# A change to a kernel

A Trainium2 kernel in Tile. Each change is traced through the code before it is run; then its result is given, and at the end why.

## The inputs

From the reference program:

~~~python
D_MODEL = 1024
BATCH = 1
SEQ = 256
DEPTH = 2
N_MIXERS = 2
N_RWKV_LAYERS = (DEPTH + N_MIXERS - 1) // N_MIXERS
N_DIFF_LAYERS = DEPTH // N_MIXERS
NORM_EPS = 1e-6
RW_HEAD = 64
RW_HEADS = D_MODEL // RW_HEAD
RW_WIDTH = RW_HEADS * RW_HEAD
RW_N_PROJ = 4
RW_N_MIX = 6
DECAY_LORA = max(32, int(round(1.8 * D_MODEL ** 0.5 / 32)) * 32)
ICLR_LORA = max(32, int(round(1.8 * D_MODEL ** 0.5 / 32)) * 32)
GN_EPS = 64e-5
DA_HEADS = 8
DA_QK_DIM = D_MODEL // DA_HEADS // 2
DA_V_DIM = 2 * DA_QK_DIM
DA_WIDTH = DA_HEADS * DA_V_DIM
DA_SUBLN_EPS = 1e-5
ROPE_THETA = 10000.0
Q_BLOCK = 128
PLE_DIM = 256
N_A_LAYERS = DEPTH // 2
N_B_LAYERS = DEPTH - N_A_LAYERS
D_FF = 2816
FFN_HALF = 0.5
SSM_EXPAND = 2
SSM_D_INNER = SSM_EXPAND * D_MODEL
SSM_HEAD_DIM = 64
SSM_HEADS = SSM_D_INNER // SSM_HEAD_DIM
SSM_GROUPS = 4
SSM_STATE = 128
SSM_CONV = 4
SSM_CHUNK = 256
SSM_CONV_DIM = SSM_D_INNER + 2 * SSM_GROUPS * SSM_STATE
SSM_IN_DIM = SSM_D_INNER + SSM_CONV_DIM + SSM_HEADS
def setup_inputs(seed=0):
    out = dict(first_inputs(seed))
    for name, value in second_inputs(seed + 1).items():
        if name != "x":
            out[name + "_2"] = value
    return out
def setup_inputs(seed=0):
    import zlib
    import numpy as np
    out = dict(_drawn_inputs(seed))
    spreads = {}
    factors = {'rw_w1': 8.0,
     'rw_w2': 8.0,
     'rw_k_k': 2.859,
     'rw_ln_b': 4.516,
     'da_lq1': 5.737,
     'da_lk1': 8.0,
     'da_lq2': 4.596,
     'da_lk2': 7.792,
     'pe_norm': 3.29,
     'ssm_conv_b_2': 5.06,
     'kv_norm_2': 5.269,
     'k_norm_2': 8.0,
     'attn_norm_2': 8.0,
     'q_norm_2': 8.0,
     'sinks_2': 36.324}
    for name, (base, spread) in spreads.items():
        noise = np.random.default_rng([zlib.crc32(name.encode()), seed]).standard_normal(out[name].shape)
        drawn = base * np.exp(spread * noise) if base else spread * noise
        out[name] = __import__('jax').numpy.asarray(drawn.astype(out[name].dtype))
    for name, factor in factors.items():
        out[name] = (out[name] * factor).astype(out[name].dtype)
    return out
~~~

## The kernel

This version passes the check below. Parts that the changes do not touch are left out, as marked.

~~~python
import math
from contextlib import contextmanager
import concourse.bass as bass
import concourse.tile as tile
from concourse import mybir
from concourse._compat import with_exitstack
F32 = mybir.dt.float32
F32R = mybir.dt.float32r
F16 = mybir.dt.float16
BF16 = mybir.dt.bfloat16
AF = mybir.ActivationFunctionType
ALU = mybir.AluOpType
AX = mybir.AxisListType
PSUM = bass.MemoryType.PSUM
DRAM = bass.MemoryType.DRAM
P = 128
D = 1024
NEG = -1.0e30
NREF = 1
BANKS = {}
DT0 = 0
SO = "c0 x0 x1 x2 z0 p0 x3 z2 z1 p1 z3 a4 p2 a8 p3"
SR = 20, 26, 11, 10
QW, QS, QT = (4, 6), 6, 4
FR, KW = 6, 4
SW1, SW2 = (17, 13), (25, 12)
SH, ST = 5, (0, 9, 24, 33)
FH, FG, FP, OP = 70, (30, 2), 50, (6, 0, 4, 6)
WB = {}
LAM0 = 0.8 - 0.6 * math.exp(-0.3)
C_ID, C_TRI, C_TRIS, C_CAUS, C_COS, C_SIN, C_KEEP, C_LEV, C_OH, C_END = 0, 128, 256, 384, 512, 640, 768, 768, 1664, 2048
# ... lines 32 to 62 left out
def weave(*gens):
    gens = list(gens)
    while gens:
        for g in list(gens):
            try:
                next(g)
            except StopIteration:
                gens.remove(g)
def take(gen, n):
    for _ in range(n):
        next(gen)
        yield
def chain(*gens):
    for g in gens:
        yield from g
def par(*gens):
    gens = list(gens)
    while gens:
        for g in list(gens):
            try:
                next(g)
            except StopIteration:
                gens.remove(g)
        yield
def spread(n, m, gen):
    at = 0
    for i in range(m):
        while at * m < (i + 1) * n:
            at += 1
            if next(gen, gen) is gen:
                return
        yield
    yield from gen
def spaced(n, *gens):
    for g in gens:
        yield from g
        for _ in range(n):
            yield
def when(cond, gen):
    while not cond():
        yield
    yield from gen
def after(n, gen):
    for _ in range(n):
        yield
    yield from gen
class Net:
    def __init__(self, ctx, tc, I, out, cst, dbg=None):
        self.tc, self.nc, self.I, self.out = tc, tc.nc, I, out
        self.dbg = dbg or {}
        nc = tc.nc
        self.V, self.A, self.T, self.G = nc.vector, nc.scalar, nc.tensor, nc.gpsimd
        self.uid, self.at = 0, None
        en = lambda name, bufs, **k: ctx.enter_context(tc.tile_pool(name=name, bufs=bufs, **k))
        self.cp = en("cp", 1)
        self.wp = en("wp", 1)
        self.sp = en("sp", 36)
        self.mp = en("mp", 4)
        self.pp = en("pp", 1, space=PSUM)
        self.dp = en("dp", 1, space=DRAM)
        self.ctx = ctx
        self.prologue(cst)
    def nm(self, s):
        self.uid += 1
        return f"{s}_{self.uid}"
    def s(self, shape=(P, 512), dt=F32):
        return self.sp.tile(list(shape), dt, tag="s", name=self.nm("s"))
    def t16(self, dt=F16):
        return self.st.tile([P, 512], dt, tag="h", name=self.nm("h"), bufs=14)
    def m(self, shape, dt=F32, tag="m", bufs=24):
        pool = self.mp if tag in ("m", "ecc", "bon", "junk") else self.st
        return pool.tile(list(shape), dt, tag=tag, name=self.nm(tag), bufs=bufs)
    @contextmanager
    def stage(self, name):
        self.at = name
        with self.tc.tile_pool(name=name, bufs=1, reuse_waits="tile") as self.st:
            yield self.st
    def c(self, shape, dt=F32, name=None):
        name = self.nm(name or "c")
        return self.cp.tile(list(shape), dt, tag=name, name=name)
    def pm(self):
        n = BANKS.get(self.at, (4, 4))[0]
        return self.pp.tile([P, 512], F32, tag=f"ps{n}", name=self.nm("ps"), bufs=n)
    pt = pq = pm
    def pl(self):
        n = BANKS.get(self.at, (4, 4))[1]
        return self.pp.tile([P, 512], F32, tag=f"pl{n}", name=self.nm("pl"), bufs=n)
    def tt(self, out, a, b, op):
        self.V.tensor_tensor(out=out, in0=a, in1=b, op=op)
    def mul(self, out, a, b):
        self.tt(out, a, b, ALU.mult)
    def add(self, out, a, b):
        self.tt(out, a, b, ALU.add)
    def sub(self, out, a, b):
        self.tt(out, a, b, ALU.subtract)
    def stt(self, out, a, sc, b, op0, op1, **k):
        self.V.scalar_tensor_tensor(out=out, in0=a, scalar=sc, in1=b, op0=op0, op1=op1, **k)
    def ts(self, out, a, s1, op0, s2=None, op1=None):
        if s2 is None:
            self.V.tensor_scalar(out=out, in0=a, scalar1=s1, scalar2=None, op0=op0)
        else:
            self.V.tensor_scalar(out=out, in0=a, scalar1=s1, scalar2=s2, op0=op0, op1=op1)
    def masked(self, out, a, b, least, init=3.0e38):
        self.V.tensor_tensor_reduce(out=out, in0=a, in1=b, scale=-1.0, scalar=init, op0=ALU.add, op1=ALU.min,
                                    accum_out=least)
    def act(self, out, a, f=AF.Copy, **k):
        self.A.activation(out, a, f, **k)
    def mm(self, out, l, r, start=True, stop=True):
        self.T.matmul(out, l, r, start=start, stop=stop)
    def tr(self, out, a):
        self.T.transpose(out, a, self.ident)
    def rsqrt(self, out, a, scale, eps):
        self.ts(out, a, scale, ALU.mult, eps, ALU.add)
        self.G.tensor_tensor(out=out, in0=out, in1=self.mhalf[:, :out.free_size()].rearrange(
            "p (a b) -> p a b", a=out.shape[1]) if len(out.shape) == 3 else self.mhalf[:, :out.shape[1]], op=ALU.pow)
    def bc(self, vec, n):
        return bass.AP(tensor=vec.tensor, offset=vec.offset, ap=[[0, P], [1, n]])
    def row(self, vec, n=512, off=0, tile=None):
        t = tile or self.s()
        self.G.dma_start(t[:, :n], bass.AP(tensor=vec.tensor, offset=vec.offset + off, ap=[[0, P], [1, n]]))
        return t
    def late(self, ins):
        self.tc.keep_in_program_order(ins)
    def prologue(self, cst):
        nc, I = self.nc, self.I
        self.cdram = cst
        base = self.c([P, C_KEEP + 10 * P], F32, "base")
        self.cst = base[:, :C_KEEP]
        nc.scalar.dma_start(self.cst, cst[:, :C_KEEP])
        self.ident = self.cst[:, C_ID:C_ID + P]
        self.tri = self.cst[:, C_TRI:C_TRI + P]
        self.tris = self.cst[:, C_TRIS:C_TRIS + P]
        self.next = None
        self.colt, self.ones, self.mhalf = (base[:, C_KEEP + a * P:C_KEEP + int(b * P)] for a, b in ((0, 3), (3, 4), (4, 4.5)))
        self.vec, at = {}, C_KEEP + 576
        for name in ("da_lq1", "da_lk1", "da_lq2", "da_lk2", "da_subln", "ssm_dt_bias_2", "ssm_a_log_2", "ssm_d_2",
                     "k_norm_2", "q_norm_2", "sinks_2"):
            n = I[name].shape[-1]
            self.vec[name] = base[:, at:at + n]
            at += n
        self.V.memset(self.mhalf, -0.5)
        self.V.memset(self.ones, 1.0)
        self.cols = {}
        self.first_cols(("rw_norm", "rw_mu"), nc.scalar)
    def first_cols(self, names, queue):
        ra, at, c0 = self.s(), 0, len(self.cols) and 56
# ... lines 209 to 219 left out
    def mid_cols(self):
        self.first_cols(("da_norm", "pe_norm", "ffn_norm_2", "ssm_norm_2", "kv_norm_2"), self.G)
    def load_x(self, tile, early=False):
        self.H = {(t, f): tile[:, t * 2 + f] for t in range(2) for f in range(2)}
        for (t, f), h in self.H.items():
            ins = self.nc.sync.dma_start(h, self.I["x"][0, t * P:(t + 1) * P, f * 512:(f + 1) * 512])
            if early and t + f:
                self.late(ins)
    def residual(self):
        self.load_x(self.cp.tile([P, 4, 512], F32, tag="H", name="H"))
    def load_vec(self):
        for name, o in self.vec.items():
            self.nc.sync.dma_start(o, self.bc(self.I[name], o.shape[1]))
    def put_cols(self, rows, n, at):
        ps = self.pt()
        self.T.transpose(ps[:, :n], rows[:n, :P], self.ident[:n, :n])
        self.V.tensor_copy(self.colt[:, at:at + n], ps[:, :n])
    def more_cols(self):
        I = self.I
        rb, rc = self.s(), self.s()
        at = 0
# ... lines 241 to 254 left out
    def col(self, name, j):
        k = self.cols[name] + j
        return self.colt[:, k:k + 1]
    def wload(self, W, k0, kn, n0, nn):
# ... lines 259 to 261 left out
        raw = self.wp.tile(sh, F32, tag=f"wr{nr}", name=self.nm("wr"), bufs=nr)
        hi = self.wp.tile(sh, F32R, tag=f"wh{nh}", name=self.nm("wh"), bufs=nh)
        lo = self.wp.tile(sh, F32R, tag=f"wl{nh}", name=self.nm("wl"), bufs=nh)
        r, h, l = raw[:, :kn, :nn], hi[:, :kn, :nn], lo[:, :kn, :nn]
        ins = self.nc.sync.dma_start(r, src)
        self.nw = getattr(self, "nw", 0) + 1
        if self.nw <= 3:
            self.late(ins)
        self.act(h, r)
        self.sub(l, r, h.bitcast(F32))
        return hi, lo
    def linear(self, *a):
        weave(self.linear_g(*a))
    def linear_g(self, xT, K, W, n0, nn, evac):
        hi, lo = xT
        ps = [self.pl(), self.pl()]
        for k0 in range(0, K, 2):
            kn = min(2, K - k0)
            wh, wl = self.wload(W, k0, kn, n0, nn)
            for t in range(2):
                for j in range(kn):
                    k = k0 + j
                    o = ps[t][:, :nn]
                    xh = hi[k][:, t * P:(t + 1) * P]
                    xl = lo[k][:, t * P:(t + 1) * P]
                    self.mm(o, xh, wh[:, j, :nn], start=(k == 0), stop=False)
                    self.mm(o, xh, wl[:, j, :nn], start=False, stop=False)
                    self.mm(o, xl, wh[:, j, :nn], start=False, stop=(k == K - 1))
                yield
        for t in range(2):
            evac(t, ps[t][:, :nn])
    def linear_cm_g(self, xT, K, W, n0, nn, evac):
        hi, lo = xT
        ps = [self.pl() for _ in range(nn // 256)]
        for k0 in range(0, K, 2):
            wh, wl = self.wload(W, k0, 2, n0, nn)
            for i, o in enumerate(ps):
                for q in range(2):
                    c, w = o[:, q * 256:(q + 1) * 256], slice((i * 2 + q) * P, (i * 2 + q + 1) * P)
                    for j in range(2):
                        k = k0 + j
                        self.mm(c, wh[:, j, w], hi[k], start=(k == 0 and q == 0), stop=False)
                        self.mm(c, wh[:, j, w], lo[k], start=False, stop=False)
                        self.mm(c, wl[:, j, w], hi[k], start=False, stop=(k == K - 1 and q == 1))
                yield
        for i, o in enumerate(ps):
            evac(i, o)
    def linear2_g(self, xT, K, W, n0, evac):
        hi, lo = xT
        ps = self.pl()
        for k0 in range(0, K, 4):
            kn = min(4, K - k0)
            wh, wl = self.wload(W, k0, kn, n0, 256)
            for t in range(2):
                o = ps[:, t * 256:(t + 1) * 256]
                for j in range(kn):
                    k = k0 + j
                    xh = hi[k][:, t * P:(t + 1) * P]
                    xl = lo[k][:, t * P:(t + 1) * P]
                    self.mm(o, xh, wh[:, j, :256], start=(k == 0 and t == 0), stop=False)
                    self.mm(o, xh, wl[:, j, :256], start=False, stop=False)
                    self.mm(o, xl, wh[:, j, :256], start=False, stop=(k == K - 1 and t == 1))
                yield
        evac(ps)
    def splitT(self, src, nk, gains=(None,)):
        outs = [([], []) for _ in gains]
        weave(self.split_g(src, range(0, nk, 2), gains, outs))
        return outs
    def split_g(self, src, ks, gains, outs):
        for k0 in ks:
            ps = self.pt()
            for j in range(2):
                for t in range(2):
                    self.tr(ps[:, j * 256 + t * P:j * 256 + (t + 1) * P], src(t, k0 + j))
            for g, (his, los) in zip(gains, outs):
                hi, lo = self.s((P, 2, 256), F32R), self.s((P, 2, 256), F32R)
                if g is None:
                    v = ps[:].rearrange("p (a b) -> p a b", a=2)
                    self.act(hi[:], v)
                    self.sub(lo[:], v, hi[:].bitcast(F32))
                else:
                    for j in range(2):
                        v = ps[:, j * 256:(j + 1) * 256]
                        self.act(hi[:, j], v, scale=g(k0 + j))
                        self.stt(lo[:, j], v, g(k0 + j), hi[:, j].bitcast(F32), ALU.mult, ALU.subtract)
                for j in range(2):
                    his.append(hi[:, j])
                    los.append(lo[:, j])
            yield
    def ssq(self, f, ss):
        for t in range(2):
            junk = self.m((P, 512), BF16, "junk", 1)
            self.act(junk[:], self.H[t, f], AF.Square, accum_out=ss[:, f, t:t + 1])
    def rstd_of(self, ss, eps=1e-6):
        r = self.m([P, 2])
        self.add(r[:], ss[:, 0], ss[:, 1])
        self.rsqrt(r[:], r[:], 1.0 / D, eps)
        return r
    def rstd(self):
        ss = self.m([P, 2, 2])
        for f in range(2):
            self.ssq(f, ss)
        return self.rstd_of(ss)
    def hsrc(self, t, k):
        return self.H[t, k // 4][:, (k % 4) * P:(k % 4 + 1) * P]
    def begin(self, gains):
        if self.next is None:
            return self.rstd(), self.splitT(self.hsrc, 8, gains)
        n, self.next = self.next, None
        return n
    def finish(self, l0, l1, gains):
        weave(l0)
        if not gains:
            weave(l1)
            return
        ss = self.m([P, 2, 2])
        outs = [([], []) for _ in gains]
        self.ssq(0, ss)
        weave(l1, self.split_g(self.hsrc, (0, 2), gains, outs))
        weave(self.split_g(self.hsrc, (4, 6), gains, outs))
        self.ssq(1, ss)
        self.next = self.rstd_of(ss), outs
    def halves(self, x, K, W, scale=None):
        return [self.linear_g(x, K, W, f * 512, 512, self.resid(f, scale)) for f in range(2)]
    def gain(self, name, off=0):
        return lambda k: self.col(name, off + k)
    def scaled(self, r, f):
        o = self.m([P, 2])
        self.ts(o[:], r[:], f, ALU.mult)
        return o
    def resid(self, f, scale=None):
        def ev(t, ps):
            hh = self.H[t, f]
            if scale is None:
                self.add(hh, ps, hh)
            else:
                self.stt(hh, ps, scale[:, t:t + 1], hh, ALU.mult, ALU.add)
        return ev
    def ffn(self, i, j, nxt, kv=False):
        I = self.I
# ... lines 402 to 406 left out
        def row():
            ps = self.pq()
            for t in range(2):
                self.ts(dg[:, t], self.ident, r[:, t:t + 1], ALU.mult)
                self.mm(ps[:, t * P:(t + 1) * P], self.ones, dg[:, t])
            self.act(R[:], ps[:, :256])
            yield
# ... lines 414 to 418 left out
            def ev1(i, ps):
                v, th = self.s((P, 2, 256)), self.s((P, 2, 256))
                self.mul(v[:], ps[:].rearrange("p (a b) -> p a b", a=2), Rb)
                self.act(th[:], v[:], AF.Tanh, scale=0.5)
                self.stt(v[:], th[:], 1.0, v[:], ALU.add, ALU.mult)
                u.append(v)
            def ev3(i, ps):
                v = u[i]
                self.mul(v[:], ps[:].rearrange("p (a b) -> p a b", a=2), v[:])
                hi, lo = self.s((P, 2, 256), F32R), self.s((P, 2, 256), F32R)
                self.act(hi[:], v[:])
                self.sub(lo[:], v[:], hi[:].bitcast(F32))
                for j in range(2):
                    ghi.append(hi[:, j])
                    glo.append(lo[:, j])
# ... lines 434 to 441 left out
    def ple_proj(self, i):
        I = self.I
# ... lines 444 to 448 left out
        scr = self.pps[i] = self.dp.tile([4, P, 512], F32, tag=f"pp{i}", name=f"pp{i}")
        for g in range(4):
            def ev(ps, g=g):
                o = self.s()
                self.act(o[:], ps[:])
                self.G.dma_start(scr[g], o[:])
# ... lines 455 to 465 left out
        def half(f):
            def ev(t, ps):
                th = self.s()
                self.act(th[:], ps, AF.Tanh, scale=rh[:, t:t + 1])
                self.stt(th[:], th[:], 1.0, pp[t, f][:], ALU.add, ALU.mult)
                hh = self.H[t, f]
                self.stt(hh, th[:], 0.5, hh, ALU.mult, ALU.add)
            return self.linear_g(x, 8, self.I["pe_w_gate"][i], f * 512, 512, ev)
        self.finish(half(0), half(1), nxt)
    def final_norm(self):
        r, xs = self.begin(self.gains("final"))
        ss = self.m([P, 2, 2])
        for f in range(2):
            g = self.row(self.I["final_norm"], 512, f * 512)
            for t in range(2):
                hh = self.H[t, f]
                self.stt(hh, hh, r[:, t:t + 1], g[:], ALU.mult, ALU.mult)
            self.ssq(f, ss)
        r2 = self.rstd_of(ss)
        self.mul(r2[:], r2[:], r[:])
        self.next = r2, xs
    def rwkv(self, nxt):
# ... lines 488 to 492 left out
        t2 = lambda ap: ap.rearrange("p (t c) -> p t c", t=2)
# ... lines 494 to 500 left out
        tw, mask, ecc = hold[:, 0:2], hold[:, 2].rearrange("p (a b) -> p a b", a=2), hold[:, 3, :8]
# ... lines 502 to 515 left out
        for k0 in range(0, 8, 2):
# ... lines 517 to 526 left out
        def mixf(q, k0):
            o = b((P, 2, 256))
            for j in range(2):
                k = k0 + j
                self.stt(o[:, j], dx[k // 2][:, j], self.col("rw_mu", q * 8 + k), hT[k // 2][:, j], ALU.mult, ALU.add)
            return o
        def mix(q, his, los):
            for k0 in range(0, 8, 2):
                f = mixf(q, k0)
                hi, lo = self.s((P, 2, 256), F32R), self.s((P, 2, 256), F32R)
                self.act(hi[:], f[:])
                self.sub(lo[:], f[:], hi[:].bitcast(F32))
                for j in range(2):
                    his.append(hi[:, j])
                    los.append(lo[:, j])
                yield
        def lora():
            at = self.cols["rw_mu"] + 32
            for q in range(2):
                self.mul(wm[:, :, q], wa[:, :, q], self.colt[:, at + q * 8:at + q * 8 + 8].unsqueeze(2).broadcast_to([P, 8, 64]))
            ps = self.pq()
            for k in range(8):
                for w, x in ((wa, hT), (wm, dx)):
                    self.mm(ps[:, :256], w[:, k].rearrange("p a b -> p (a b)"), x[k // 2][:, k % 2], start=(w is wa and k == 0), stop=(w is wm and k == 7))
                if k % 2:
                    yield
            self.act(tw[:64, 0], ps[:64, :256], AF.Tanh)
            self.act(tw[64:, 1], ps[64:, :256])
        xk, xr, xg, xv = (([], []) for _ in range(4))
        vc, mu, sg, bon, Q, R, B, K, Y = ({} for _ in range(9))
        def value(g):
            def ev(ps):
                m = mu[g] = hold[:, 3, 8 + g * 8:16 + g * 8]
                self.V.tensor_reduce(out=m, in_=h8(ps[:]), axis=AX.X, op=ALU.add)
                self.ts(m, m, 1.0 / 64, ALU.mult)
                o = vc[g] = self.s()
                self.sub(h8(o[:]), h8(ps[:]), b8(m))
            return self.linear2_g(xv, 8, win, 2048 + g * 256, ev)
        def gate(g):
            def ev(ps):
                o = sg[g] = self.s()
                self.act(o[:], ps[:], AF.Tanh, scale=0.5)
                self.stt(o[:], o[:], 1.0, ps[:], ALU.add, ALU.mult)
            return self.linear2_g(xg, 8, win, 3072 + g * 256, ev)
        def rows(tag, names, g):
            o = self.m([P, len(names) + len(names) % 2, 256], tag=tag, bufs=1)
            for j, n in enumerate(names):
                a = I[n]
                nc.scalar.dma_start(o[:, j], bass.AP(tensor=a.tensor, offset=a.offset + g * 256, ap=[[0, P], [1, 256]]))
            return o
        def pre(g):
# ... lines 578 to 611 left out
            def evk(ps):
                kk, sq = b(), b()
                self.mul(t2(kk[:]), t2(ps[:]), both(kw[:, 0]))
                self.act(sq[:], kk[:], AF.Square)
                self.stt(kr[:], kr[:], 1.0, ps[:], ALU.add, ALU.mult)
                ss = self.m([P, 8])
                self.V.tensor_reduce(out=ss[:], in_=h8(sq[:]), axis=AX.X, op=ALU.add)
# ... lines 619 to 624 left out
            def evr(ps):
                u = b()
                self.mul(u[:], ps[:], kr[:])
                self.mul(ecp[:], ps[:], ecp[:])
                pmul(kr[:], kr[:], ecn[:])
                pmul(t2(u[:]), t2(u[:]), both(kw[:, 2]))
                o = bon[g] = hold[:, 3, 40 + g * 8:48 + g * 8]
                self.V.tensor_reduce(out=o, in_=h8(u[:]), axis=AX.X, op=ALU.add)
                R[g], K[g] = ecp, kr
            yield from self.linear2_g(xk, 8, win, 1024 + g * 256, evk)
            yield from self.linear2_g(xr, 8, win, g * 256, evr)
        state = self.m([P, 4, 2, P], tag="S", bufs=1)
        qr, GB, kv, r0, XT, S = {}, {}, {}, {}, {}, {}
        hs = [slice(hd * P, (hd + 1) * P) for hd in range(4)]
        H_ = lambda hd: slice(hd * 64, hd * 64 + 64)
        E_ = lambda hd: slice((hd % 2) * 64, (hd % 2) * 64 + 64)
        sm = lambda dt=F32: self.m([P, 256], dt, "sa", 8)
        def scores(t, g):
            o = qr[t, g] = self.m([P, 2, 2, P], tag="qr", bufs=3)
            bk = self.m([P, 2, 2, P], tag="bk", bufs=2)
            for d, pair in ((o, (Q, R)), (bk, (B, K))):
                ps = self.pt()
                for pr in range(2):
                    for a, X in enumerate(pair):
                        self.tr(ps[:, (pr * 2 + a) * P:(pr * 2 + a + 1) * P], X[g][:, t * 256 + pr * P:t * 256 + (pr + 1) * P])
                self.act(d[:].rearrange("p a b c -> p (a b c)"), ps[:])
                yield
            G = GB[t, g] = self.m([P, 2, 4, P], tag="GB", bufs=4)
            Gk = self.m([P, 2, 4, P], tag="GK", bufs=2)
            for hd in range(4):
                e, pr = E_(hd), hd // 2
                ps = self.pq()
                x = o[e, pr].rearrange("p a b -> p (a b)")
                self.mm(ps[:, 0:256], bk[e, pr, 0], x)
                self.mm(ps[:, 256:512], bk[e, pr, 1], x)
                for d, at in ((G, 0), (Gk, 256)):
                    self.mul(d[:, :, hd], t2(ps[:, at:at + 256]), mask)
                yield
            dt, xt, xx = self.t16(), self.t16(), self.t16()
            self.add(v4(dt[:]), G[:, 0], bc4(self.ident))
            self.mul(v4(xt[:]), v4(dt[:]), bc4(lev[:, 0]))
            pv = self.pq()
            for a in range(2):
                for hd in range(4):
                    self.mm(pv[:, a * 256 + hd * 64:a * 256 + hd * 64 + 64], Gk[:, a, hd], vc[g][:, t * 256 + hd * 64:t * 256 + hd * 64 + 64])
            k = kv[t, g] = self.m([P, 512], tag="kv", bufs=3)
            self.act(k[:], pv[:])
            if t == 0:
                r0[g] = sm(F32R)
                self.V.tensor_copy(r0[g][:], pv[:, :256])
            ps = self.pq()
            for q in hs:
                self.mm(ps[:, q], xt[:, q], i16)
            self.act(xx[:], ps[:])
            yield
            for lv in range(1, 7):
                ps = self.pq()
                for q in hs:
                    self.mm(ps[:, q], dt[:, q], xx[:, q])
                mp = self.t16()
                self.mul(v4(mp[:]), v4(ps[:]), bc4(lev[:, lv]))
                yield
                pa = self.pq()
                for q in hs:
                    self.mm(pa[:, q], mp[:, q], xt[:, q])
                if lv < 6:
                    pb = self.pq()
                    for q in hs:
                        self.mm(pb[:, q], xt[:, q], mp[:, q])
                    xt, xx = self.t16(), self.t16()
                    if True:
                        self.act(xt[:], pa[:])
                    else:
                        self.V.tensor_copy(xt[:], pa[:])
                    self.act(xx[:], pb[:])
                else:
                    x = XT[t, g] = self.m([P, 512], F32R, "XT", 4)
                    self.act(x[:], pa[:])
                yield
        def solve(t, g):
            G, X = GB[t, g], XT[t, g]
            V_ = lambda hd: vc[g][:, t * 256 + hd * 64:t * 256 + hd * 64 + 64]
# ... lines 707 to 781 left out
        def stream(g):
            return chain(pre(g), par(chain(scores(0, g), solve(0, g)), after(SH, scores(1, g))), solve(1, g), post(g))
# ... lines 784 to 792 left out
        def residual():
            tile = self.cp.tile([P, 4, 512], F32, tag="H", name="H")
            self.late(self.V.memset(tile[:, :, 0:1], 0.0))
            self.load_x(tile)
            yield
# ... lines 798 to 804 left out
    def diff(self, nxt):
# ... lines 806 to 813 left out
        self.V.tensor_reduce(out=ls[:], in_=lt[:, :128].rearrange("p (a c) -> p a c", a=2), axis=AX.X, op=ALU.add)
# ... lines 815 to 825 left out
        def qk(q, f):
            rot = {}
            def ev(t, ps):
                p8 = ps.rearrange("p (h d) -> p h d", d=64)
                cs = tab[q, t]
                a, b = self.s(), self.s()
                a8, b8 = (z[:].rearrange("p (h d) -> p h d", d=64) for z in (a, b))
                bb = lambda ap: ap.unsqueeze(1).broadcast_to([P, 8, ap.shape[1]])
                self.mul(a8, p8, bb(cs[:, 0]))
                self.mul(b8[:, :, 0:32], p8[:, :, 32:64], bb(cs[:, 1, 0:32]))
                self.mul(b8[:, :, 32:64], p8[:, :, 0:32], bb(cs[:, 1, 32:64]))
                self.G.tensor_tensor(out=a[:], in0=a[:], in1=b[:], op=ALU.add)
                rot[t] = a
# ... lines 839 to 849 left out
        def val(f):
            def ev(t, ps):
                o = vv[t, f] = self.s()
                self.act(o[:], ps, scale=r[:, t:t + 1])
            return self.linear_g(x, 8, win, 2048 + f * 512, 512, ev)
        def gate(f):
            def ev(t, ps):
                o = sg[t, f] = self.s()
                self.act(o[:], ps, AF.Tanh, scale=rh[:, t:t + 1])
                self.stt(o[:], o[:], 1.0, ps, ALU.add, ALU.mult)
            return self.linear_g(x, 8, win, 3072 + f * 512, 512, ev)
        caus = self.cst[:, C_TRIS:C_CAUS + P]
        self.late(self.V.memset(self.tris, 0.0))
        blocks = ((0, slice(0, P)), (1, slice(P, 384)))
        def head(hd):
            f, cs = hd // 4, slice((hd % 4) * 128, (hd % 4) * 128 + 128)
            qT, kT = qkT[0, hd], qkT[1, hd]
            E, mx, sm = [], [self.m([P, 2]) for _ in range(2)], [self.m([P, 2]) for _ in range(2)]
            for c in range(2):
                rs = slice(c * 64, c * 64 + 64)
                ps = self.pq()
                self.mm(ps[:, 0:P], qT[rs, 0:P], kT[rs, 0:P])
                self.mm(ps[:, P:384], qT[rs, P:256], kT[rs, :])
                S = e()
                E.append(S)
                for t, sl in blocks:
                    self.masked(S[:, sl], ps[:, sl], caus[:, P - t * P:], mx[t][:, c:c + 1])
                    self.act(S[:, sl], S[:, sl], AF.Exp, scale=-1.0, bias=mx[t][:, c:c + 1], accum_out=sm[t][:, c:c + 1])
                yield
            for t, sl in blocks:
                self.V.reciprocal(sm[t][:], sm[t][:])
                self.mul(sm[t][:, 1:2], sm[t][:, 1:2], nlam[:])
                self.ts(E[1][:, sl], E[1][:, sl], sm[t][:, 1:2], ALU.mult)
                self.stt(E[0][:, sl], E[0][:, sl], sm[t][:, 0:1], E[1][:, sl], ALU.mult, ALU.add)
            ps = self.pt()
            for b in range(3):
                self.tr(ps[:, b * P:(b + 1) * P], E[0][:, b * P:(b + 1) * P])
            aT = E[1]
            self.act(aT[:, :384], ps[:, :384])
            yield
            po = self.pq()
            self.mm(po[:, :P], aT[:, 0:P], vv[0, f][:, cs])
            self.mm(po[:, P:256], aT[:, P:256], vv[0, f][:, cs], stop=False)
            self.mm(po[:, P:256], aT[:, 256:384], vv[1, f][:, cs], start=False)
            for t in range(2):
                if (t, f) not in oo:
# ... lines 896 to 902 left out
        def post(f):
            for t in range(2):
                o, ss = oo[t, f]
                self.rsqrt(ss[:], ss[:], 1.0 / 128, 1e-5)
                self.ts(ss[:], ss[:], rh[:, t:t + 1], ALU.mult, 1.0 - LAM0, ALU.mult)
                o4 = o[:].rearrange("p (h d) -> p h d", d=128)
                self.mul(o4, o4, ss[:].unsqueeze(2).broadcast_to([P, 4, 128]))
                self.mul(o[:], o[:], sg[t, f][:])
                yield
            yield from self.split_g(lambda t, k: oo[t, f][0][:, (k % 4) * P:(k % 4 + 1) * P], (4 * f, 4 * f + 2), (None,), outs)
# ... lines 913 to 920 left out
    def ssm(self, nxt):
# ... lines 922 to 941 left out
            def ev(t, ps):
                o = u[t] = self.s()
                self.act(o[:], ps, scale=r[:, t:t + 1])
# ... lines 945 to 955 left out
        sc, at = self.m([P, 1024], tag="sc", bufs=1), 0
        def cut(n):
            nonlocal at
            at += n
            return sc[:, at - n:at]
# ... lines 961 to 963 left out
        def steps():
# ... lines 965 to 976 left out
            self.act(o[:64, 0:256], ps[:64, 0:256])
            ps = self.pq()
            for t in range(2):
                self.T.transpose(ps[:, t * 64:(t + 1) * 64], o[:64, t * P:(t + 1) * P], self.ident[:64, :64])
# ... lines 981 to 983 left out
            for t in range(2):
                self.stt(dtv[:, t], dtv[:, t], r[:, t:t + 1], self.vec["ssm_dt_bias_2"], ALU.mult, ALU.add)
        BT, CT = {}, {}
        weave(proj_cm(4096, lambda k0, o: BT.update({k0: o[:, 0], k0 + 1: o[:, 1]})), after(DT0, steps()))
        f64 = lambda z: z.rearrange("p a b -> p (a b)")
        na, ex, z, z2, po = (cut(64).rearrange("p (a b) -> p a b", a=2) for _ in range(5))
        self.stt(f64(na), f64(dtv), -1.0, f64(dtv), ALU.mult, ALU.min)
        self.act(f64(ex), f64(na), AF.Exp)
        self.ts(f64(z), f64(ex), 2.0, ALU.add)
# ... lines 993 to 996 left out
        for n in (15, 13, 11, 9, 7, 5, 3):
            self.stt(f64(po), f64(po), 1.0 / n, f64(z2), ALU.add, ALU.mult)
        self.stt(f64(po), f64(po), 1.0, f64(z), ALU.add, ALU.mult)
        self.ts(f64(dtv), f64(dtv), 0.0, ALU.max)
        self.stt(f64(dtv), f64(po), 2.0, f64(dtv), ALU.mult, ALU.add)
        ar = cut(32)
        self.act(ar, self.vec["ssm_a_log_2"], AF.Exp)
        dta = cut(128).rearrange("p (a b c) -> p a b c", a=2, b=2)
        for t in range(2):
            for q in range(2):
                self.stt(dta[:, t, q], dtv[:, t], -1.0, ar, ALU.mult, ALU.mult)
        pa = self.pq()
        d2 = lambda t: dta[:, t].rearrange("p a b -> p (a b)")
        self.mm(pa[:, 0:64], self.tri, d2(0))
        self.mm(pa[:, 64:128], self.tri, d2(1), stop=False)
        self.mm(pa[:, 64:128], self.ones, d2(0), start=False)
        acum, nac = cut(128), cut(128)
        self.V.tensor_copy(acum, pa[:, :128])
        self.ts(nac, pa[:, :128], -1.0, ALU.mult)
        pb = self.pq()
        for t in range(2):
            self.tr(pb[:64, t * P:(t + 1) * P], acum[:, t * 64:(t + 1) * 64])
        aT = self.m([64, 512], F32R, "aT", 1)
        self.act(aT[:, 0:256], pb[:64, 0:256])
        self.sub(aT[32:64, 0:256], pb[32:64, 0:256], aT[32:64, 0:256].bitcast(F32))
        self.V.tensor_copy(aT[:, 256:384], aT[:, 128:256].bitcast(F32))
        hdt = cut(64).rearrange("p (a b) -> p a b", a=2)
        self.ts(f64(hdt), f64(dtv), 0.5, ALU.mult)
        hD = cut(32)
        self.ts(hD, self.vec["ssm_d_2"], 0.5, ALU.mult)
        sb = self.m([P, 8, P], BF16, "sb", 1)
        idb, mneg = sb[:, 0], sb[:, 1]
        self.late(self.V.tensor_copy(idb, self.ident))
        self.ts(mneg, self.tri, 1.0, ALU.subtract, -NEG, ALU.mult)
        b8 = lambda ap: ap.unsqueeze(2).broadcast_to([P, 8, 64])
        h8 = lambda ap: ap.rearrange("p (h d) -> p h d", d=64)
        outs = [([], [])]
        xs, dtx, sz, py = {}, {}, {}, {}
        def xproj(g):
            xcm = {}
            yield from proj_cm(2048 + g * 512, lambda k0, o: xcm.update({k0: o[:, 0], k0 + 1: o[:, 1]}))
            for t in range(2):
                ps = self.pt()
                for k in range(4):
                    self.tr(ps[:, k * P:(k + 1) * P], xcm[k][:, t * P:(t + 1) * P])
                a, b = xs[t, g], dtx[t, g] = self.s(), self.s()
                self.mul(h8(a[:]), h8(ps[:]), b8(hD[:, g * 8:(g + 1) * 8]))
                self.mul(h8(b[:]), h8(ps[:]), b8(hdt[:, t, g * 8:(g + 1) * 8]))
                yield
        def zproj(g):
            def ev(t, ps):
                o = sz[t, g] = self.s()
                self.act(o[:], ps, AF.Tanh, scale=rh[:, t:t + 1])
                self.stt(o[:], o[:], 1.0, ps, ALU.add, ALU.mult)
            return self.linear_g(x, 8, win, g * 512, 512, ev)
        def heads(g):
            ps = self.pq()
            self.mm(ps[:, 0:256], BT[g][:, 0:P], CT[g])
            self.mm(ps[:, 256:384], BT[g][:, P:256], CT[g][:, P:256])
            cb = self.s()
            self.act(cb[:, :384], ps[:, :384], scale=0.25)
            sel = self.m([64, 8, P], F32R, "sel", 1)
            for q in range(2):
                self.late(self.V.tensor_copy(sel[q * 32:(q + 1) * 32], self.ident[q * 32:(q + 1) * 32, q * 32 + g * 8:q * 32 + g * 8 + 8]
                                   .unsqueeze(2).broadcast_to([32, 8, P])))
            py[g] = [self.pq(), self.pq()]
            p0, p1 = py[g]
            yield
            for q in range(8):
                hd = g * 8 + q
                ps = self.pq()
                self.mm(ps[:, 0:384], sel[:, q], aT[:, :384], stop=False)
                self.mm(ps[:, 0:P], idb, mneg, start=False, stop=False)
                self.mm(ps[:, 256:384], idb, mneg, start=False)
                E = e()
                self.act(E[:, 0:256], ps[:, 0:256], AF.Exp, bias=nac[:, hd:hd + 1])
                self.act(E[:, 256:384], ps[:, 256:384], AF.Exp, bias=nac[:, 64 + hd:64 + hd + 1])
                self.mul(E[:, :384], E[:, :384], cb[:, :384])
                hs = slice(q * 64, (q + 1) * 64)
                d0, d1 = dtx[0, g], dtx[1, g]
                self.mm(p0[:, hs], E[:, 0:P], d0[:, hs])
                self.mm(p1[:, hs], E[:, P:256], d0[:, hs], stop=False)
                self.mm(p1[:, hs], E[:, 256:384], d1[:, hs], start=False)
                yield
            for t in range(2):
                self.add(xs[t, g][:], py[g][t][:], xs[t, g][:])
            yield
        def post(g):
            for t in range(2):
                y, ss = xs[t, g], self.m([P, 1])
                self.stt(y[:], y[:], rh[:, t:t + 1], sz[t, g][:], ALU.mult, ALU.mult)
                self.act(sz[t, g][:], y[:], AF.Square, accum_out=ss[:])
                self.rsqrt(ss[:], ss[:], 1.0 / 512, 1e-6)
                self.act(y[:], y[:], scale=ss[:])
                yield
            yield from self.split_g(lambda t, k: xs[t, g][:, (k % 4) * P:(k % 4 + 1) * P], (4 * g, 4 * g + 2),
                                    (self.gain("ssm_gate_norm_2"),), outs)
# ... lines 1094 to 1108 left out
        def allheads():
            for g in range(4):
                yield from when(lambda: "c0" in done and f"x{g}" in done, spread(10, SR[g], heads(g)))
                done.add(f"h{g}")
        weave(chain(*(piece(w) for w in SO.split())), allheads())
        self.finish(l0, l1, nxt)
    def shared_kv(self, r, x):
        I = self.I
        self.kT, self.kv, vv = {}, {}, self.s()
# ... lines 1118 to 1136 left out
        ps = self.pt()
# ... lines 1138 to 1140 left out
        kT = self.s((P, 2, 256))
        self.act(kT[:].rearrange("p a b -> p (a b)"), ps[:])
        self.kT = kT
    def bias_vec(self):
        lh = self.s()[:33, :16]
        self.V.memset(lh, 1.0)
        self.G.dma_start(lh[:32], self.I["rel_bias_2"])
        oh = self.s()
        self.G.dma_start(oh[:33, :384], self.cdram[:33, C_OH:C_OH + 384])
        ps = self.pq()
        self.mm(ps[:16, :384], lh, oh[:33, :384])
        vec = self.s()
        self.V.tensor_copy(vec[:16, :384], ps[:16, :384])
        self.scr = self.dp.tile([16, P, 384], F32, tag="scr", name="scr")
        self.G.dma_start(self.scr[:], vec[:16, :384].unsqueeze(1).broadcast_to([16, P, 384]))
    def swa(self, nxt):
# ... lines 1157 to 1167 left out
        h8 = lambda ap: ap.rearrange("p (h d) -> p h d", d=64)
        qT = {}
        def qproj(f):
            qq, pss, ss = {}, [], self.m([P, 2, 8])
            def ev(t, ps):
                sq = qq[t] = self.s()
                self.act(sq[:], ps, AF.Square)
                self.V.tensor_reduce(out=ss[:, t], in_=h8(sq[:]), axis=AX.X, op=ALU.add)
                self.ts(ss[:, t], ss[:, t], er[:, t:t + 1], ALU.add)
                pss.append(ps)
                self.G.tensor_tensor(out=ss[:, t], in0=ss[:, t], in1=self.mhalf[:, :8], op=ALU.pow)
            yield from self.linear_g(x, 8, I["w_q_2"][0], f * 512, 512, ev)
            for _ in range(QW[f]):
                yield
            for t in range(2):
                self.mul(h8(qq[t][:]), h8(pss[t]), ss[:, t].unsqueeze(2).broadcast_to([P, 8, 64]))
            for k0 in range(0, 4, 2):
                ps = self.pt()
                for j in range(2):
                    for t in range(2):
                        self.tr(ps[:, j * 256 + t * P:j * 256 + (t + 1) * P], qq[t][:, (k0 + j) * P:(k0 + j + 1) * P])
                o = self.s((P, 2, 256))
                self.act(o[:].rearrange("p a b -> p (a b)"), ps[:])
                qT[f * 4 + k0], qT[f * 4 + k0 + 1] = o[:, 0], o[:, 1]
                yield
        nsk = self.m([P, 16], tag="nsk", bufs=1)
        self.ts(nsk[:], sk, -1.0, ALU.mult)
        ohi, olo = {}, {}
        blocks = ((0, slice(0, P)), (1, slice(P, 384)))
        SS = {}
        def front(pr):
            kv = pr // 4
            for e_ in range(2):
                hd, rs = pr * 2 + e_, slice(e_ * 64, e_ * 64 + 64)
                ps = self.pq()
                self.mm(ps[:, 0:P], qT[pr][rs, 0:P], self.kT[rs, kv, 0:P])
                self.mm(ps[:, P:384], qT[pr][rs, P:256], self.kT[rs, kv, :])
                S = e()
                mx, sm, es = self.m([P, 2]), self.m([P, 2]), self.m([P, 2])
                for q, sl in blocks:
                    self.masked(S[:, sl], ps[:, sl], bias[:, hd, P - q * P:], mx[:, q:q + 1], nsk[:, hd:hd + 1])
                for q, sl in blocks:
                    self.act(S[:, sl], S[:, sl], AF.Exp, scale=-1.0, bias=mx[:, q:q + 1], accum_out=sm[:, q:q + 1])
                self.act(es[:], mx[:], AF.Exp, bias=sk[:, hd:hd + 1])
                SS[hd] = S, sm, es
                yield
        def back(pr):
            kv = pr // 4
            pT = []
            for e_ in range(2):
                S, sm, es = SS.pop(pr * 2 + e_)
                self.add(sm[:], sm[:], es[:])
                self.V.reciprocal(sm[:], sm[:])
# ... lines 1221 to 1223 left out
                for b_ in range(3):
                    self.tr(pt[:, b_ * P:(b_ + 1) * P], S[:, b_ * P:(b_ + 1) * P])
                pT.append(e())
                self.act(pT[e_][:, :384], pt[:, :384])
                yield
            v = lambda t: self.kv[t][:, kv * 64:(kv + 1) * 64]
            po = self.pq()
            for e_ in range(2):
                rs = slice(e_ * 64, e_ * 64 + 64)
                self.mm(po[rs, 0:P], v(0), pT[e_][:, 0:P])
                self.mm(po[rs, P:256], v(0), pT[e_][:, P:256], stop=False)
                self.mm(po[rs, P:256], v(1), pT[e_][:, 256:384], start=False)
            hi, lo = self.m([P, 256], F32R, "ohi", 8), self.m([P, 256], F32R, "olo", 8)
            self.act(hi[:], po[:, :256])
            self.sub(lo[:], po[:, :256], hi[:].bitcast(F32))
            ohi[pr], olo[pr] = hi[:], lo[:]
            yield
        def pairs():
            yield from front(0)
            for pr in range(1, 8):
                yield from front(pr)
                yield from back(pr - 1)
            yield from back(7)
        ps_, q1 = pairs(), qproj(1)
# ... lines 1248 to 1253 left out
    def dump(self, name):
        if name in self.dbg:
            for t in range(2):
                for f in range(2):
                    self.nc.sync.dma_start(self.dbg[name][t * P:(t + 1) * P, f * 512:(f + 1) * 512], self.H[t, f])
    def store(self):
        for f in range(2):
            for t in range(2):
                self.nc.sync.dma_start(self.out[0, t * P:(t + 1) * P, f * 512:(f + 1) * 512], self.H[t, f])
    def gains(self, stage):
        g = self.gain
        return {
            "ple0": (g("pe_norm"),), "diff": (g("da_norm"),), "ple1": (g("pe_norm", 8),), "final": (g("final"),),
            "ffn00": (g("ffn_norm_2"),), "ssm": (g("ssm_norm_2"),), "ffn01": (g("ffn_norm_2", 8),),
            "ffn10": (g("ffn_norm_2", 16), g("kv_norm_2")), "swa": (g("attn_norm_2"),), "ffn11": (g("ffn_norm_2", 24),),
        }[stage]
# ... lines 1270 to 1298 left out
STAGES = ("rwkv", "ple0", "diff", "ple1", "final", "ffn00", "ssm", "ffn01", "ffn10", "swa", "ffn11")
@with_exitstack
def net_kernel(ctx, tc, names, aps, cst, out, stages=STAGES, dbg=None):
    Net(ctx, tc, dict(zip(names, aps)), out, cst, dbg).run(stages)
_INS = [
# ... lines 1304 to 1310 left out
_OUTS = [((1, 256, 1024), "float32")]
def kernel(**inputs):
# ... lines 1313 to 1319 left out
    for name in _INS:
        a = _np.ascontiguousarray(inputs[name])
        arrays[f"in_{name}_dram"] = a
        args.append(nc.dram_tensor(f"in_{name}_dram", a.shape, _mybir.dt.from_np(a.dtype), kind="ExternalInput").ap())
    a = constants()
    arrays["in_constants_dram"] = a
    cst = nc.dram_tensor("in_constants_dram", a.shape, _mybir.dt.from_np(a.dtype), kind="ExternalInput").ap()
    shape, dtype = _OUTS[0]
    out = nc.dram_tensor("out_0_dram", shape, _mybir.dt.from_np(_np.dtype(dtype)), kind="ExternalOutput").ap()
# ... lines 1329 to 1333 left out
~~~

## The check

Each version is built for the chip and then run in the instruction-level simulator with its race detector on. The run must end, and the outputs must be finite and agree with the reference within bounds. A version can fail by a data race, a semaphore race, a deadlock, NaN or inf, wrong values, a read of memory that it has not written, or a refusal by the build. The simulator fills memory that was never written with NaN and refuses most reads of bytes that still belong to an earlier tile. Tile gives a tile its slot at its first write; tiles of one tag take their slots in the order in which the code first writes them, while other ready work may be reordered; a deadlock over slots is found when the kernel is built.

## Change 1, to the kernel above

~~~diff
--- before.py
+++ after.py
@@ -121,6 +121,7 @@
         self.pp = en("pp", 1, space=PSUM)
         self.dp = en("dp", 1, space=DRAM)
         self.ctx = ctx
+        self.pair = {}
         self.prologue(cst)
     def nm(self, s):
         self.uid += 1
@@ -300,8 +301,11 @@
                     c, w = o[:, q * 256:(q + 1) * 256], slice((i * 2 + q) * P, (i * 2 + q + 1) * P)
                     for j in range(2):
                         k = k0 + j
-                        self.mm(c, wh[:, j, w], hi[k], start=(k == 0 and q == 0), stop=False)
-                        self.mm(c, wh[:, j, w], lo[k], start=False, stop=False)
+                        if k == 0:
+                            self.mm(c, wh[:, j, w], hi[k], start=(q == 0), stop=False)
+                            self.mm(c, wh[:, j, w], lo[k], start=False, stop=False)
+                        else:
+                            self.mm(c.unsqueeze(1).broadcast_to([P, 2, 256]), wh[:, j, w], self.pair[id(hi), k][:], start=False, stop=False)
                         self.mm(c, wl[:, j, w], hi[k], start=False, stop=(k == K - 1 and q == 1))
                 yield
         for i, o in enumerate(ps):
@@ -334,16 +338,21 @@
                 for t in range(2):
                     self.tr(ps[:, j * 256 + t * P:j * 256 + (t + 1) * P], src(t, k0 + j))
             for g, (his, los) in zip(gains, outs):
-                hi, lo = self.s((P, 2, 256), F32R), self.s((P, 2, 256), F32R)
                 if g is None:
+                    hi, lo = self.s((P, 2, 256), F32R), self.s((P, 2, 256), F32R)
                     v = ps[:].rearrange("p (a b) -> p a b", a=2)
                     self.act(hi[:], v)
                     self.sub(lo[:], v, hi[:].bitcast(F32))
                 else:
                     for j in range(2):
                         v = ps[:, j * 256:(j + 1) * 256]
-                        self.act(hi[:, j], v, scale=g(k0 + j))
-                        self.stt(lo[:, j], v, g(k0 + j), hi[:, j].bitcast(F32), ALU.mult, ALU.subtract)
+                        hl = self.s((P, 2, 256), F32R)
+                        self.act(hl[:, 0], v, scale=g(k0 + j))
+                        self.stt(hl[:, 1], v, g(k0 + j), hl[:, 0].bitcast(F32), ALU.mult, ALU.subtract)
+                        his.append(hl[:, 0])
+                        los.append(hl[:, 1])
+                        self.pair[id(his), k0 + j] = hl
+                    continue
                 for j in range(2):
                     his.append(hi[:, j])
                     los.append(lo[:, j])
~~~

### Trace

1. The diff, hunk by hunk.
 - Hunk 1 adds the dict `self.pair` before `self.prologue(cst)`. It touches no memory.
 - Hunk 2, `linear_cm_g`: k = 0 keeps its three matmuls per `(q, j)`. For k ≥ 1 the `hi[k]` and `lo[k]` products become one matmul. Its moving operand is the tile `self.pair[id(hi), k][:]`, shape [128, 2, 256], and its output is `c` viewed as [128, 2, 256] with a middle step of 0. It touches the `pl` banks.
 - Hunk 3, `split_g` with a gain: two tiles of tag `s`, which were hi of two k and lo of two k, become one tile per k, with hi in `[:, 0]` and lo in `[:, 1]`. Each is appended, recorded in `self.pair`, and followed by `continue`. The allocation of `hi, lo` moves under `g is None`.

2. Does `self.pair` exist before its first use? `self.pair = {}` stands ahead of `self.prologue(cst)` in `__init__`, and `split_g` runs only in later stages. The dict is there.

3. Does the `continue` skip an append that is needed? With a gain, each trip of j appends `hl[:, 0]` and `hl[:, 1]` itself, and the old append loop is reached only for `g is None`, where `hi` and `lo` are bound. For `k0 = 0` the lists receive entries 0 and 1; for `k0 = 4`, entries 4 and 5; for `k0 = 6`, entries 6 and 7. The `continue` belongs to the loop over `zip(gains, outs)`, since the j loop has ended at that indent. The `yield` after the gains is still reached. The order and count are the same as before.

4. Does the slot order or count of tag `s` change? Before, one gain took two tiles of 512 words per `k0`; now it takes two tiles of 512 words, one per j. With the two gains of `ffn10`, four before and four after. The first writes now come as `act` of tile j = 0, then `act` of tile j = 1. Before, they were `act` into hi, then `stt` into lo. Each tile's first write follows its `self.s()` at once, so call order and first-write order agree. The pool's 36 slots see equal demand.
   Lifetimes could differ, because a tile now ends with the later of one k's hi and lo rather than with two k's of one half. Both halves of both k are read by the same consumers, so the four regions stay live until the last projection either way.

5. Is each `hl` fully written before the matmul reads it whole? `self.act(hl[:, 0], v, scale=g(k0 + j))` writes columns 0 to 255, and `self.stt(hl[:, 1], ...)` writes 256 to 511. The second reads `hl[:, 0]` written on another engine; both are tile accesses, so the dependency is tracked. `self.pair[...][:]` reads both halves, so it depends on both writers. The dtype is F32R, as before, and so is the stationary `wh`. No unwritten byte is read.

6. Is the key right? `split_g` stores under `id(his)`, where `his` is the list inside `outs`. `begin` returns those same `outs`, from `splitT` or from `self.next`, and `linear_cm_g` unpacks `hi, lo = xT`. The gains table gives a non-None gain for every stage it lists, `ssm` and the ffn stages among them.
   Could an id be reused after a list is freed? A later list with the same id would store all of its own keys 0 to 7 before being read, overwriting the old ones. The calls to `linear_cm_g` in `ffn`, and whatever `proj_cm` does, are partly left out; the printed lines show no caller with a list from elsewhere. The `None`-gain lists of `diff` have no pair entry, but no printed line passes them to `linear_cm_g`.

7. Shapes of the new matmul. The moving operand has 2 × 256 = 512 columns, the limit the Trainium skill gives for the moving operand. The output names 512 positions over 256 distinct fp32 columns of one bank: for q = 0 columns 0 to 255, for q = 1 columns 256 to 511. Dim 0 still steps one partition, and step 0 is an element step in a later dim. The bank is not crossed. The Trainium skill states no bar on a step of 0 in a matmul output; whether the builder has one is not shown.

8. The written bits, by hand, with K = 8.
 - k = 0, q = 0: `start=True` clears the bank's bits, and columns 0 to 255 are overwritten and set. The `lo` matmul adds, and the `wl` matmul adds.
 - k = 1, q = 0 (j = 1 of the same pair): the bits are set, and the broadcast matmul carries `start=False`. Streaming positions 0 to 255 adds wh·hi; positions 256 to 511 name the same columns and add wh·lo.
 - q = 1, k = 0: the bits of columns 256 to 511 are clear from the start; the `hi` matmul overwrites and sets them, and `lo` adds. Then k = 1 is added by the broadcast form.
 - Middle, k = 4: all bits are set, so every step adds.
 - Last, k = 7, q = 1: broadcast add, then `wl` with `stop=True`.
 No broadcast matmul meets a clear bit or carries `start`; the branch `if k == 0` ensures that.

9. Do two additions to one element inside one matmul both count? The Trainium skill's PSUM page says that a matmul without `first_mm` adds where the bit is set, element by element, and the TensorE page says that one column is streamed per cycle. The two visits to a column lie 256 columns apart, so on this account both sums land. If the write were instead done as one gather, add and scatter, only wh·lo would survive and the values would be badly wrong. The Trainium skill does not say how a repeated output element inside one matmul is treated; its warning on repeated destinations concerns DMA. This stays an open risk, not a shown fault.

10. Ordering against neighbours. The matmuls before and after on `c` are on TensorE, whose PSUM writes land in issue order by the Trainium skill. `evac` reads `o` later through a tracked tile. The step-0 view covers the same bytes of the tile as `c`, so the tracked range is the same.

11. Weighing. Keys, slots, bits and shapes close on printed lines. The riskiest new access is the write through `c.unsqueeze(1).broadcast_to([P, 2, 256])`. It rests on per-element accumulation, and `if k == 0:` keeps it off every overwrite. Lost additions would give finite wrong values, ranked next; a refusal of the step-0 output comes after that. The forecast is a narrow pass.

Verdict before the run: it passes the check (chance of passing: 54 in 100).

### Result

The version was refused by the build.

~~~text
AssertionError: Matmult output 0 (pl_1332_5710): the access pattern [[512, 128], [0, 2], [1, 256]] ([step, count] pairs, steps in elements) names some elements more than once. No semaphore wait can go between two writes of one instruction, and bass does not define which of them stays (an accumulating DMA loses additions). Name each element once, or split the instruction into several, each waiting for the one before to complete.
  line 77, in chain: yield from g
  line 73, in take: next(gen)
  line 308, in linear_cm_g: self.mm(c.unsqueeze(1).broadcast_to([P, 2, 256]), wh[:, j, w], self.pair[id(hi), k][:], start=False, stop=False)
  line 172, in mm: self.T.matmul(out, l, r, start=start, stop=stop)
~~~

## Why change 1 failed

Another version passed the same check. Against the failing version (the hunks that bear on the fault; 5 others are left out):

~~~diff
--- before.py
+++ after.py
@@ -121,7 +121,6 @@
         self.pp = en("pp", 1, space=PSUM)
         self.dp = en("dp", 1, space=DRAM)
         self.ctx = ctx
-        self.pair = {}
         self.prologue(cst)
     def nm(self, s):
         self.uid += 1
@@ -301,11 +300,8 @@
                     c, w = o[:, q * 256:(q + 1) * 256], slice((i * 2 + q) * P, (i * 2 + q + 1) * P)
                     for j in range(2):
                         k = k0 + j
-                        if k == 0:
-                            self.mm(c, wh[:, j, w], hi[k], start=(q == 0), stop=False)
-                            self.mm(c, wh[:, j, w], lo[k], start=False, stop=False)
-                        else:
-                            self.mm(c.unsqueeze(1).broadcast_to([P, 2, 256]), wh[:, j, w], self.pair[id(hi), k][:], start=False, stop=False)
+                        self.mm(c, wh[:, j, w], hi[k], start=(k == 0 and q == 0), stop=False)
+                        self.mm(c, wh[:, j, w], lo[k], start=False, stop=False)
                         self.mm(c, wl[:, j, w], hi[k], start=False, stop=(k == K - 1 and q == 1))
                 yield
         for i, o in enumerate(ps):
@@ -338,21 +334,16 @@
                 for t in range(2):
                     self.tr(ps[:, j * 256 + t * P:j * 256 + (t + 1) * P], src(t, k0 + j))
             for g, (his, los) in zip(gains, outs):
+                hi, lo = self.s((P, 2, 256), F32R), self.s((P, 2, 256), F32R)
                 if g is None:
-                    hi, lo = self.s((P, 2, 256), F32R), self.s((P, 2, 256), F32R)
                     v = ps[:].rearrange("p (a b) -> p a b", a=2)
                     self.act(hi[:], v)
                     self.sub(lo[:], v, hi[:].bitcast(F32))
                 else:
                     for j in range(2):
                         v = ps[:, j * 256:(j + 1) * 256]
-                        hl = self.s((P, 2, 256), F32R)
-                        self.act(hl[:, 0], v, scale=g(k0 + j))
-                        self.stt(hl[:, 1], v, g(k0 + j), hl[:, 0].bitcast(F32), ALU.mult, ALU.subtract)
-                        his.append(hl[:, 0])
-                        los.append(hl[:, 1])
-                        self.pair[id(his), k0 + j] = hl
-                    continue
+                        self.act(hi[:, j], v, scale=g(k0 + j))
+                        self.stt(lo[:, j], v, g(k0 + j), hi[:, j].bitcast(F32), ALU.mult, ALU.subtract)
                 for j in range(2):
                     his.append(hi[:, j])
                     los.append(lo[:, j])
~~~

The rule comes from the message: an instruction's output must name each element once. The DMA page gives the like rule for a DMA destination.

In `linear_cm_g`, `c` is 256 columns of a `pl` bank. `c.unsqueeze(1).broadcast_to([P, 2, 256])` puts a dimension of step 0 and count 2 before them, which the message prints as `[[512, 128], [0, 2], [1, 256]]`. The moving tile `self.pair[id(hi), k][:]` supplies 2 × 256 = 512 columns, so 512 output positions per partition fall on 256 elements, each named twice. The change meant the hi and lo products to add up inside one matmul.

The branch `if k == 0` lets the first trip through. By the loop order, the first such call is k = 1, q = 0, where `self.mm` is refused while the program is still being built. The message shows line and pattern, not k.

The second hunk of the repair cures it: hi and lo again go out as two matmuls into plain `c`, with `start=(k == 0 and q == 0)` on the first. The first and third hunks only remove `self.pair` and restore the separate hi and lo tiles, whose layout the message does not fault.

On a chip. The build refuses this version, so no program exists and nothing reaches a chip.

The trace in hindsight. Step 7 went wrong. It wrote down that "The output names 512 positions over 256 distinct fp32 columns of one bank" and then closed on "The Trainium skill states no bar on a step of 0 in a matmul output", the absence of a rule. Step 9 saw the same repetition, set the DMA page's warning aside as concerning DMA, and argued that "both sums land" from per-element accumulation. That account describes separate matmuls.

The printed line was enough to raise the alarm: `broadcast_to` stands on the output operand, whereas the other broadcasts in the printed code are on inputs or DMA sources. Step 11 then ranked refusal last, behind wrong values, although a refusal at build comes before any value exists.

Step 8 had already taken the second visit for an addition, in "positions 256 to 511 name the same columns and add wh·lo", with nothing to support it. Its account of which bits are set, and steps 3 to 6 on slots, appends and keys, agree with the code, but the build stopped before the program was run.

To carry over. When a change puts `broadcast_to` or a step of 0 on the output of a matmul, compare the positions named with the distinct elements: here 512 against 256 was refused by the build, whatever accumulation was meant to do.
